# A change to a kernel

A Trainium2 kernel in Tile for eight cores. Each change is traced through the code before it is run; then its result is given, and at the end why.

## The inputs

From the reference program:

~~~python
D_MODEL = 1024
BATCH = 1
SEQ = 512
DEPTH = 2
CHUNK = 64
N_META = 16
Q_BLOCK = 128
EPS = 1e-6
N_BRANCH = 4
CONV_W = D_MODEL // 4
CONV_K = 3
MLSTM_HEADS = 4
MLSTM_HEAD_DIM = D_MODEL // 16
MLSTM_W = MLSTM_HEADS * MLSTM_HEAD_DIM
S5_GROUP_CH = 16
S5_W = D_MODEL // 4
S5_GROUPS = S5_W // S5_GROUP_CH
S5_STATE = 64
S5_DT_MIN = 1e-3
S5_DT_MAX = 1e-1
S5_C_SCALE = 0.5
MLA_HEADS = 8
MLA_NOPE = 64
MLA_ROPE = 32
MLA_V = 64
MLA_Q_LORA = 3 * D_MODEL // 8
MLA_KV_LORA = D_MODEL // 4
ROPE_THETA = 10000.0
MLA_W = MLA_HEADS * MLA_V
BRANCH_WIDTHS = (CONV_W, MLSTM_W, S5_W, MLA_W)
MIX_W = CONV_W + MLSTM_W + S5_W + MLA_W
D_FF = 4 * D_MODEL
IN_SPLITS = (
    N_BRANCH * D_MODEL,
    CONV_W, CONV_W, CONV_W,
    MLSTM_W, MLSTM_W, MLSTM_W, MLSTM_W,
    MLSTM_HEADS, MLSTM_HEADS,
    S5_W,
    MLA_Q_LORA, MLA_KV_LORA, MLA_ROPE,
)
IN_W = sum(IN_SPLITS)
kernel_name = "chunk_causal_gated_hybrid_encoder"
~~~

The reference program's inputs, by name, type and shape, before any split over the cores:

~~~text
x: bfloat16 [1, 512, 1024]
meta: bfloat16 [16, 1024]
norm_gains: bfloat16 [2, 4, 1024]
w_in: bfloat16 [2, 1024, 6824]
conv_w: bfloat16 [2, 3, 256]
mlstm_gate_b: bfloat16 [2, 8]
mlstm_norm: bfloat16 [2, 256]
s5_a_re: bfloat16 [2, 16, 64]
s5_a_im: bfloat16 [2, 16, 64]
s5_log_step: bfloat16 [2, 16]
s5_b_re: bfloat16 [2, 16, 64, 16]
s5_b_im: bfloat16 [2, 16, 64, 16]
s5_c_re: bfloat16 [2, 16, 16, 64]
s5_c_im: bfloat16 [2, 16, 16, 64]
s5_d: bfloat16 [2, 256]
s5_glu: bfloat16 [2, 256, 512]
mla_q_norm: bfloat16 [2, 384]
mla_kv_norm: bfloat16 [2, 256]
mla_w_uq: bfloat16 [2, 384, 768]
mla_w_ukv: bfloat16 [2, 256, 1024]
w_branch: bfloat16 [2, 1280, 1024]
w_out: bfloat16 [2, 1024, 1024]
mlp_w1: bfloat16 [2, 1024, 4096]
mlp_w2: bfloat16 [2, 4096, 1024]
~~~

## The kernel

This version passes the check below. Parts that the changes do not touch are left out, as marked.

~~~python
import numpy as np
import concourse.bass as bass
from concourse import mybir
F32, F16, BF = mybir.dt.float32, mybir.dt.float16, mybir.dt.bfloat16
AF = mybir.ActivationFunctionType
ALU = mybir.AluOpType
AX = mybir.AxisListType
D, T, NM, EPS = 1024, 528, 16, 1e-6
X0 = 496
SC = 96.0 ** -0.5
S5S = 64.0
TWO_PI = 6.2831845
MAGIC = 12582912.0
GROUPS = [list(range(8))]
LNEXP, SINTANH, EXPTANH = "natural_log_exp_and_others", "silu_and_others", "exp_and_others"
OFF_CB, OFF_Q, OFF_K, OFF_V, OFF_O, OFF_IF, OFF_SU, OFF_CQ, OFF_KR = 4096, 4864, 5120, 5376, 5632, 5888, 5896, 6152, 6792
def input_shard_spec():
    c = ("core_a", "core_b", "hbm")
    return {
        "x": (None, c, None), "meta": (c, None), "conv_w": (None, None, c), "mlstm_norm": (None, c),
        "s5_a_re": (None, c, None), "s5_a_im": (None, c, None), "s5_log_step": (None, c),
        "s5_b_re": (None, c, None, None), "s5_b_im": (None, c, None, None),
        "s5_c_re": (None, c, None, None), "s5_c_im": (None, c, None, None), "s5_d": (None, c),
        "mla_w_uq": (None, None, c), "mla_w_ukv": (None, None, c), "w_branch": (None, None, c),
        "mlp_w1": (None, None, c), "mlp_w2": (None, c, None),
    }
# ... lines 27 to 41 left out
    return (qcs.astype(np.float32), np.stack(own).astype(np.float32), sel, np.eye(128, dtype=np.float16),
            np.broadcast_to(np.arange(T, dtype=np.float32), (128, T)).copy())
def kernel(tc, ins, outs):
    nc = tc.nc
    class Ordered:
        def __init__(self, eng):
            self.eng = eng
        def __getattr__(self, name):
            f = getattr(self.eng, name)
            def call(*a, **k):
                return tc.keep_in_program_order(f(*a, **k))
            return call
    V, S, TE, PO, SY = (Ordered(e) for e in (nc.vector, nc.scalar, nc.tensor, nc.gpsimd, nc.sync))
    P = nc.gpsimd
# ... lines 56 to 60 left out
    with ExitStack() as st:
# ... lines 62 to 66 left out
        def big(nm):
            return pp.tile([128, 1024], F32, name=nm, tag="big", bufs=2)
        spare = pp.tile([128, 512], F32, name="spare", tag="spare")
        def warm(n):
            for _ in range(n):
                TE.matmul(spare[:], lhsT=eye[:], rhs=cosT[0][:, 0:512], start=True, stop=True)
        def small(shape, dtype, nm):
            return pp.tile(shape, dtype, name=nm, tag="sm", bufs=3)
        def ctile(shape, dtype, nm):
            return cp.tile(shape, dtype, name=nm, tag=nm)
        def atile(shape, dtype, nm, bufs=1, tag=None):
            return ap_.tile(shape, dtype, name=nm, tag=tag or nm, bufs=bufs)
        def ttile(dtype, nm, bufs=2, shape=(128, T), tag=None):
            return tp_.tile(list(shape), dtype, name=nm, tag=tag or nm, bufs=bufs)
        def act_set(name):
            S.preload_act_table_set(name)
        ACT = S.activation
        def hold_tile(t):
            tc.keep_in_program_order(P.memset(t, 0.0))
        act_set(LNEXP)
# ... lines 87 to 89 left out
        eye = ctile([128, 128], F16, "eye")
# ... lines 91 to 95 left out
        W = [dict(), dict()]
        win = ins["w_in"]
        def rows(ap, kk):
            return ap.rearrange("(k p) c -> p k c", p=128)
        def cols(l, base, n):
            return rows(win[l, :, bass.ds(base, n)], 8)
        def load_L(l):
            w = W[l]
            w["L"] = wp.tile([128, 8, 680], BF, name=f"wl{l}", tag="wl")
            for k in range(0, 8, 4):
                SY.dma_start(out=w["L"][:, k:k + 4, 0:672], in_=rows(win[l, :, OFF_CQ:OFF_CQ + 672], 8)[:, k:k + 4])
            SY.dma_start(out=w["L"][:, :, 672:680], in_=rows(win[l, :, OFF_IF:OFF_IF + 8], 8))
            w["gb"] = wp.tile([66, 8], BF, name=f"gb{l}", tag=f"gb{l}")
            SY.dma_start(out=w["gb"][:], in_=ins["mlstm_gate_b"][l].partition_broadcast(66))
        def load_A(l, hold):
            w = W[l]
            w["A"] = wp.tile([128, 8, 128], BF, name=f"wa{l}", tag=f"wa{l}")
            if hold:
                hold_tile(w["A"][0:1, 0, 0:1])
            for i, o in enumerate((OFF_SU, OFF_CB, OFF_CB + 256, OFF_CB + 512)):
                SY.dma_start(out=w["A"][:, :, 32 * i:32 * i + 32], in_=cols(l, pid * 32 + o, 32))
        def load_C(l):
            w = W[l]
            w["C"] = wp.tile([128, 8, 128], BF, name=f"wc{l}", tag=f"wc{l}")
            other = (pid + 1 - (pid % 2) * 2) * 32
            for i, (b, o) in enumerate(((pid * 32, OFF_O), (other, OFF_O), (pid * 32, OFF_V), (other, OFF_V))):
                SY.dma_start(out=w["C"][:, :, 32 * i:32 * i + 32], in_=cols(l, b + o, 32))
        def load_U(l):
            w = W[l]
            w["UKV"] = wp.tile([128, 2, 128], BF, name=f"ukv{l}", tag=f"ukv{l}")
            SY.dma_start(out=w["UKV"][:], in_=rows(ins["mla_w_ukv"][l], 2))
            w["UQ"] = wp.tile([128, 3, 128], BF, name=f"uq{l}", tag=f"uq{l}")
            uq = ins["mla_w_uq"][l].rearrange("(k p) c -> p k c", p=128)
            SY.dma_start(out=w["UQ"][:, :, 0:96], in_=uq)
            SY.dma_start(out=w["UQ"][:, :, 96:112], in_=uq[:, :, 80:96])
            SY.dma_start(out=w["UQ"][:, :, 112:128], in_=uq[:, :, 64:80])
        def load_B(l):
            w = W[l]
            w["B"] = wp.tile([128, 8, 128], BF, name=f"wb{l}", tag=f"wb{l}")
            head = (pid // 2) * 64
            SY.dma_start(out=w["B"][:, :, 0:64], in_=cols(l, head + OFF_Q, 64))
            SY.dma_start(out=w["B"][:, :, 64:128], in_=cols(l, head + OFF_K, 64))
        def load_G(l, hold):
            w = W[l]
            w["G"] = wp.tile([128, 8, 4, 128], BF, name=f"wg{l}", tag="wg")
            if hold:
                hold_tile(w["G"][0:1, 0, 0, 0:1])
            for b in range(4):
                SY.dma_start(out=w["G"][:, :, b, :], in_=cols(l, pid * 128 + b * 1024, 128))
        def load_br(l, hold):
            w = W[l]
            w["GLU"] = wp.tile([128, 2, 512], BF, name=f"glu{l}", tag="glu")
            w["BR"] = wp.tile([128, 10, 128], BF, name=f"br{l}", tag="br")
            if hold:
                hold_tile(w["GLU"][0:1, 0, 0:1])
            wb = ins["w_branch"][l]
            gl_ = ins["s5_glu"][l].rearrange("(r j c) n -> r j c n", j=2, c=16)
# ... lines 153 to 162 left out
        def load_gr(l, i):
            w = W[l]
            w[f"g{i}"] = wp.tile([66, D], BF, name=f"gr{l}{i}", tag=f"gr{i}")
            SY.dma_start(out=w[f"g{i}"][:], in_=ins["norm_gains"][l, i].partition_broadcast(66))
        def load_O(l, hold):
            w = W[l]
            w["O"] = wp.tile([128, 8, D], BF, name=f"wo{l}", tag="wo")
            if hold:
                hold_tile(w["O"][0:1, 0, 0:1])
            for c in range(2):
                SY.dma_start(out=w["O"][:, :, 512 * c:512 * c + 512], in_=rows(ins["w_out"][l], 8)[:, :, 512 * c:512 * c + 512])
            load_gr(l, 1)
        def load_ff(l, hold):
            w = W[l]
            w["1"] = wp.tile([128, 8, 512], BF, name=f"w1{l}", tag="w1")
            if hold:
                hold_tile(w["1"][0:1, 0, 0:1])
            SY.dma_start(out=w["1"][:], in_=rows(ins["mlp_w1"][l], 8))
            w["2"] = wp.tile([128, 4, D], BF, name=f"w2{l}", tag="w2")
            SY.dma_start(out=w["2"][:], in_=rows(ins["mlp_w2"][l], 4))
            load_gr(l, 3)
# ... lines 184 to 186 left out
        are = ctile([128, 2], BF, "are")
# ... lines 188 to 191 left out
        for g in range(2):
            P.dma_start(out=lst[64 * g:64 * g + 64, :], in_=ins["s5_log_step"][:, g].partition_broadcast(64))
        tau = ttile(F32, "tau_s", 1)
        P.dma_start(out=tau[:], in_=tau_d[:, :])
        epsb = ctile([128, 1], F32, "epsb")
        V.memset(epsb[:], EPS)
        lneps = ctile([64, 1], F32, "lneps")
        V.memset(lneps[:], float(np.log(EPS / 64)))
        b80 = ctile([64, 1], F32, "b80")
        V.memset(b80[:], 80.0)
        ones1 = ctile([128, 1], F32, "ones1")
        V.memset(ones1[:], 1.0)
        neg1 = ctile([1, 1], F32, "neg1")
# ... lines 205 to 220 left out
        V.memset(vv[:], 1.0)
        mv = ctile([128, 5, 128], F16, "mv")
        V.memset(mv[:], 1.0)
        mx = ctile([128, 5], F32, "mx")
        V.memset(mx[:], 0.0)
        SL = atile([128, 6, 66], F16, "SL")
# ... lines 227 to 234 left out
        e32 = ctile([66, 66], F32, "e32")
        V.tensor_copy(e32[:], eye[0:66, 0:66])
        def collect(dst, src, stream=None, **kw):
            with tc.collective(replica_groups=GROUPS, shared_outs=[dst], sems=1, stream=stream) as cc:
                (recv,) = cc.sems
                inc = cc.remote_dma_broadcast_einops(dst, src, remote_sem=recv, **kw)
                cc.wait_inc(recv, inc, acquire=[dst])
        def mm(nm_, m, terms, meta=True, wide=False):
            ps = big(nm_) if meta or wide else small([128, 512], F32, nm_)
            n = len(terms)
            for i, (lt, rx, rm) in enumerate(terms):
                ox = ps[0:m, 512:1024] if meta else ps[0:m, 0:512]
                if len(rx.shape) == 3:
                    ox = ox.rearrange("p (r t) -> p r t", r=rx.shape[1])
                TE.matmul(ox, lhsT=lt, rhs=rx, start=i == 0, stop=i == n - 1)
                if meta:
                    om = ps[0:m, X0:512]
                    if len(rm.shape) == 3:
                        om = om.rearrange("p (r t) -> p r t", r=rm.shape[1])
                    TE.matmul(om, lhsT=lt, rhs=rm, start=i == 0, stop=i == n - 1)
            return ps[:, X0:1024] if meta else ps[:, :]
        def tt(o, a, b, op, e=V):
            e.tensor_tensor(o, a, b, op)
        def rstd(rs, s0, s1, eps):
            t_ = ttile(F32, "sse", 2, (66, 1))
            n = rs.shape[0]
            V.tensor_scalar(t_[0:n], s0, eps, None, ALU.add)
            ACT(rs, s1, AF.Ln, bias=t_[0:n])
            ACT(rs, rs, AF.Exp, scale=-0.5)
        gTs = []
        def make_gT():
            gps = small([128, 74], F16, "gps")
            g16 = ctile([74, 128], F16, "g16")
            V.tensor_copy(g16[:], gain[:])
            TE.transpose(gps[:, 0:74], g16[:], eye[0:74, 0:74])
            gT = ctile([128, 74], F32, "gT")
            V.tensor_copy(gT[:], gps[:])
            gTs.append(gT)
        def norm_T(n, gc, send, lo=None):
            ssq = ttile(F32, "ssq", 2, (66, 2))
            for c in range(2):
# ... lines 276 to 322 left out
        def col():
            _n[0] += 1
            return sx[:, _n[0] - 1, :]
# ... lines 326 to 329 left out
        phs = [[ttile(F32, f"ph{l}{i}", 1, tag=(("bb", "na"), ("nM", "rt"))[l][i]) for i in range(2)] for l in range(2)]
# ... lines 331 to 346 left out
        def s5_phase(l, e):
            a, b = phs[l]
            e.tensor_scalar(a[:], tau[:], ur[:, l:l + 1], None, ALU.mult)
            e.tensor_scalar(b[:], a[:], MAGIC, MAGIC, ALU.add, ALU.subtract)
            e.tensor_tensor(b[:], a[:], b[:], ALU.subtract)
            c_ = ttile(F32, "phc", 1, tag="yc")
            e.tensor_scalar(c_[:], b[:], 0.25, None, ALU.add)
            e.tensor_scalar(a[:], c_[:], MAGIC, MAGIC, ALU.add, ALU.subtract)
            e.tensor_tensor(a[:], c_[:], a[:], ALU.subtract)
        def s5_sin0():
            ACT(sth, ur, AF.Sin, scale=TWO_PI)
            ACT(cth, t2, AF.Sin, scale=TWO_PI)
        def s5_sin(l):
            ACT(sinT[l][:], phs[l][1][:], AF.Sin, scale=TWO_PI)
            ACT(cosT[l][:], phs[l][0][:], AF.Sin, scale=TWO_PI)
        BT = ctile([32, 2, 2, 128], F16, "BT")
        CT = ctile([128, 2, 3, 32], F16, "CT")
        DG = ctile([32, 2, 32], F16, "DG")
        DC = ctile([32, 2, 3, 32], F16, "DC")
# ... lines 366 to 370 left out
        def s5_loads():
            SY.dma_start(out=bre[:], in_=ins["s5_b_re"][:, :, :, :].rearrange("l g p h -> (g p) l h"))
            SY.dma_start(out=bim[:], in_=ins["s5_b_im"][:, :, :, :].rearrange("l g p h -> (g p) l h"))
            for g in range(2):
                for i, nm in enumerate(("s5_c_re", "s5_c_im")):
                    SY.dma_start(out=cbk[16 * g:16 * g + 16, :, i, 64 * g:64 * g + 64],
                                in_=ins[nm][:, g].rearrange("l h p -> h l p"))
            SY.dma_start(out=sd[:], in_=ins["s5_d"][:, :].rearrange("l c -> c l"))
            SY.dma_start(out=cw[:], in_=ins["conv_w"][:, :, :].rearrange("l k c -> c l k"))
            SY.dma_start(out=mng[:], in_=ins["mlstm_norm"][:, :].rearrange("l c -> c l"))
        def f32c(src, nm):
            return ctile(list(src.shape), F32, nm)
# ... lines 383 to 385 left out
        def s5_b():
            e = V
            V.reciprocal(den, den)
            V.tensor_scalar(den, den, S5S, None, ALU.mult)
            tt(lbr, mag, cth, ALU.mult, e)
            e.tensor_scalar(lbr, lbr, -1.0, None, ALU.add)
            tt(lbi, mag, sth, ALU.mult, e)
            tt(ta, lbr, arf, ALU.mult, e)
            tt(tb, lbi, aif, ALU.mult, e)
            tt(ta, ta, tb, ALU.add, e)
            tt(zr_, ta, den, ALU.mult, e)
            tt(tc_, lbi, arf, ALU.mult, e)
            tt(td, lbr, aif, ALU.mult, e)
            tt(tc_, tc_, td, ALU.subtract, e)
            tt(zi_, tc_, den, ALU.mult, e)
            tw2 = ctile([128, 2, 16], F32, "tw2")
            def bc(z):
                return z.unsqueeze(2).to_broadcast([128, 2, 16])
            for i, (za, zb, op) in enumerate(((zr_, zi_, ALU.subtract), (zi_, zr_, ALU.add))):
                tt(tw[:], bre[:], bc(za), ALU.mult, e)
                tt(tw2[:], bim[:], bc(zb), ALU.mult, e)
                for g in range(2):
                    ps = slice(64 * g, 64 * g + 64)
                    tt(bbk[ps, :, i, 16 * g:16 * g + 16], tw[ps], tw2[ps], op, e)
        def s5_c():
            V.tensor_copy(sdf[:], sd[:])
            V.tensor_copy(cwf[:], cw[:])
            for l in range(2):
                for i in range(3):
                    V.tensor_scalar(DC[:, l, i, :], eye[0:32, 0:32], cwf[:, l, i:i + 1], None, ALU.mult)
            V.tensor_copy(mngf[:], mng[:])
            V.tensor_scalar(cbh[:], cbk[:], 1.0 / S5S, None, ALU.mult)
            for l in range(2):
                V.tensor_scalar(DG[:, l, :], eye[0:32, 0:32], sdf[:, l:l + 1], None, ALU.mult)
        def s5_c1():
            for l in range(2):
                cps = small([128, 64], F16, "cps")
                for i in range(2):
                    TE.transpose(cps[:, 32 * i:32 * i + 32], cbh[:, l, i, :], eye[0:32, 0:32])
                V.tensor_copy(CT[:, l, 0, :], cps[:, 0:32])
                V.tensor_scalar(CT[:, l, 1, :], cps[:, 0:32], -1.0, None, ALU.mult)
                V.tensor_scalar(CT[:, l, 2, :], cps[:, 32:64], -1.0, None, ALU.mult)
        def s5_d():
            for l in range(2):
                bp = small([32, 256], F16, "bp")
                for i in range(2):
                    TE.transpose(bp[:, 128 * i:128 * i + 128], bbk[:, l, i, :], eye[:])
                V.tensor_copy(BT[:, l, :, :], bp[:].rearrange("p (a b) -> p a b", a=2))
        qcs = ctile([128, T], F32, "qcs_s")
        sel = ctile([40, 256], F16, "sel_s")
        for l in range(2):
# ... lines 437 to 445 left out
            qT, kT = ttile(F16, "qT", 1, (98, T)), ttile(F16, "kT", 1, (98, T))
# ... lines 447 to 467 left out
            def g1(wt):
                return [(wt[:, k, :], G1[:, :, k, 0:64], G1[:, :, k, 64:66]) for k in range(8)]
            def gl(lt, s0, n, rows_=128):
                return [(lt[:, s, :], GL[0:rows_, :, s0 + s, 0:64], GL[0:rows_, :, s0 + s, 64:66]) for s in range(n)]
            psA = mm("psA", 128, g1(w["A"])) if not first else None
            LD = F32 if first else F16
# ... lines 474 to 502 left out
            for i in (1, 0):
                V.tensor_scalar(dq[i][:], idl[:], lss[:, i:i + 1], None, ALU.mult)
            lps = small([128, 6, 66], F32, "lps")
            TE.matmul(lps[0:40, 5, :], lhsT=lat[:, 640:680], rhs=idl[:], start=True, stop=True)
            for k in (3, 4, 0, 1, 2):
# ... lines 508 to 512 left out
            GL = atile([128, 8, 6, 66], F16, "GL")
            collect(GL[:], SL[:], repeat="R p k f -> S p R k f")
            if first:
                psA = mm("psA", 128, g1(w["A"]))
            SA = ttile(F16, "SA", 1)
            ACT(SA[:], psA, AF.Copy)
            if first:
                load_br(0, True)
                load_O(0, False)
# ... lines 522 to 527 left out
            YS = atile([64, T], F16, "YS")
            YM = atile([32, T], F16, "YM")
            YB = atile([64, T], F16, "YB")
            co, si = cosT[l], sinT[l]
            bu = []
            def emit_bu():
                for i in range(2):
                    ps = mm("bu", 128, [(BT[:, l, i, :], SA[0:32, NM:T], SA[0:32, 0:NM])])
                    b_ = ttile(F16, f"bu{i}", 1)
                    ACT(b_[:], ps, AF.Copy)
                    bu.append(b_)
            p1, p2, p3, p4 = (ttile(F16, f"p{i}", 1) for i in range(4))
            rs_ = []
            mb = mag[:, l:l + 1].to_broadcast([128, T])
            def emit_z(i):
                z = ttile(F16, ("zi", "zr")[i], 1)
                V.tensor_tensor_scan(z[:], mb, (p3, p1)[i][:], 0.0, ALU.mult, ALU.add)
                rs_.append(z)
            def emit_p(e):
                tt(p3[:], bu[1][:], co[:], ALU.mult, e)
                tt(p4[:], bu[0][:], si[:], ALU.mult, e)
                tt(p3[:], p3[:], p4[:], ALU.subtract, e)
                if not first:
                    emit_z(0)
                tt(p1[:], bu[0][:], co[:], ALU.mult)
                tt(p2[:], bu[1][:], si[:], ALU.mult)
                tt(p1[:], p1[:], p2[:], ALU.add)
            def emit_r():
                zi, zr = rs_
                r1, r2, r3, r4 = (ttile(F16, f"p{i}", 1) for i in range(4))
                tt(r2[:], zi[:], si[:], ALU.mult, PO)
                tt(r4[:], zi[:], co[:], ALU.mult, PO)
                tt(r1[:], zr[:], co[:], ALU.mult)
                tt(r3[:], zr[:], si[:], ALU.mult)
                rs_.extend((r1, r2, r3, r4))
            GS = atile([128, 4, T], F16, "GS")
            def emit_psy():
                r1, r2, r3, r4 = rs_[2:]
                psyx = small([128, 512], F32, "psyx")
                psym = small([128, 16], F32, "psym")
                yt = [(CT[:, l, i, :], r_[:, NM:T], r_[:, 0:NM]) for i, r_ in ((0, r1), (2, r3), (1, r2), (2, r4))]
                yt.insert(0, (DG[:, l, :], SA[0:32, NM:T], SA[0:32, 0:NM]))
                for i, (lt, rx, rm) in enumerate(yt):
                    TE.matmul(psyx[0:32, :], lhsT=lt, rhs=rx, start=i == 0, stop=i == 4)
                    TE.matmul(psym[0:32, :], lhsT=lt, rhs=rm, start=i == 0, stop=i == 4)
                ACT(YS[32:64, NM:T], psyx[0:32, :], AF.Copy, scale=0.5)
                ACT(YS[32:64, 0:NM], psym[0:32, :], AF.Copy, scale=0.5)
                collect(GS[:], YS[:], repeat="R (j c) f -> S (R c) j f", sizes=dict(j=4, c=16))
            tg = {}
            class Fill:
                def __init__(self, b):
                    self.b, self.k = b, 0
                def step(self, n):
                    for _ in range(n):
                        k = self.k
                        TE.matmul(spare.rearrange("p (r t) -> p r t", r=8), lhsT=w["G"][:, k, self.b, :], rhs=G1[:, :, k, 0:64], start=k == 0, stop=k == 7)
                        self.k += 1
                def finish(self, fn=AF.Copy, sc_=1.0):
                    assert self.k == 8
                    g_ = ttile(F16, f"tg{self.b}", 1)
                    if mt:
                        psM = small([128, 16], F32, "psfm")
                        for k in range(8):
                            TE.matmul(psM.rearrange("p (r t) -> p r t", r=8), lhsT=w["G"][:, k, self.b, :], rhs=G1[:, :, k, 64:66], start=k == 0, stop=k == 7)
                    ACT(g_[:, NM:T], spare[:], fn, scale=sc_)
                    if mt:
                        ACT(g_[:, 0:NM], psM[:], fn, scale=sc_)
                    tg[self.b] = g_
            def gate(b, fn=AF.Copy, sc_=1.0):
                psx = small([128, 512], F32, "psgx")
                psM = small([128, 16], F32, "psgm") if mt else None
                for k in range(8):
                    lt = w["G"][:, k, b, :]
                    TE.matmul(psx.rearrange("p (r t) -> p r t", r=8), lhsT=lt, rhs=G1[:, :, k, 0:64], start=k == 0, stop=k == 7)
                    if mt:
                        TE.matmul(psM.rearrange("p (r t) -> p r t", r=8), lhsT=lt, rhs=G1[:, :, k, 64:66], start=k == 0, stop=k == 7)
                g_ = ttile(F16, f"tg{b}", 1)
                ACT(g_[:, NM:T], psx[:], fn, scale=sc_)
                if mt:
                    ACT(g_[:, 0:NM], psM[:], fn, scale=sc_)
                tg[b] = g_
            if first:
                s5_b()
                s5_c()
            up = ttile(F16, "up", 1, (32, T + 2))
            V.memset(up[:, 0:2], 0.0)
            tt(up[:, 2:T + 2], SA[64:96, :], SA[96:128, :], ALU.mult)
            if not first:
                emit_bu()
            if not first:
                emit_p(V)
            psC = mm("psC", 128, g1(w["C"]))
            sg = ttile(F32, "sg", 1, (64, T), tag="sg")
            vT = ttile(F16, "vT", 1, (64, T))
            ACT(sg[:], psC[0:64], AF.Relu, bias=b80[:])
            ACT(vT[:], psC[64:128], AF.Copy)
            psV = mm("psV", 32, [(DC[:, l, i, :], up[:, NM + i:T + i], up[:, i:NM + i]) for i in range(3)])
            tt(YS[0:32, :], psV[0:32], SA[32:64, :], ALU.mult)
            if first:
                s5_c1()
                s5_d()
            psk = mm("psk", 128, gl(w["UKV"], 3, 2))
            ACT(kT[0:64, :], psk[0:64], AF.Copy)
            kvT = ttile(F16, "kvT", 1, (64, T))
            ACT(kvT[:], psk[64:128], AF.Copy)
            V.tensor_copy(kT[64:96, NM:T].rearrange("p (r t) -> p r t", r=8), GL[0:32, :, 5, 0:64])
            V.tensor_copy(kT[64:96, 0:NM].rearrange("p (r t) -> p r t", r=8), GL[0:32, :, 5, 64:66])
            psq = mm("psq", 128, gl(w["UQ"], 0, 3))
            rt = ttile(F32, "rt", 1)
            tt(rt[64:128, :], psq[64:128], qcs[64:128, :], ALU.mult)
            tt(qT[64:96, :], rt[64:96, :], rt[96:128, :], ALU.add)
            ACT(qT[0:64, :], psq[0:64], AF.Copy, scale=SC)
            fA, fB = Fill(0), Fill(3)
            fA.step(3)
            if first:
                emit_bu()
            psl = mm("psl", 128, [(sel[:, 128:256], GL[0:40, :, 5, 0:64], GL[0:40, :, 5, 64:66])])
            vps = small([128, 320], F16, "vps")
            for j in range(4):
                TE.transpose(vps[:, 64 * j:64 * j + 64], kvT[:, NM + 128 * j:NM + 128 * j + 128], eye[0:64, 0:64])
            TE.transpose(vps[0:16, 256:320], kvT[:, 0:16], eye[0:64, 0:64])
            ACT(vv[:, 0:4, 0:64], vps[:, 0:256].rearrange("p (j c) -> p j c", j=4), AF.Copy)
            ACT(vv[0:16, 4, 0:64], vps[0:16, 256:320], AF.Copy)
            fA.step(4)
            if first:
                emit_p(PO)
            ACT(sg[:], sg[:], AF.Exp, scale=-1.0, bias=b80[:])
            ACT(sg[:], sg[:], AF.Ln, bias=1.0)
            ACT(sg[:], sg[:], AF.Exp, scale=-1.0)
            psm = small([128, 5, 16], F32, "psm")
            for i in range(5):
                nq = 16 if i == 4 else 128
                qs = qT[0:96, 0:16] if i == 4 else qT[0:96, NM + 128 * i:NM + 128 * i + 128]
                TE.matmul(psm[0:nq, i, :], lhsT=qs, rhs=kT[0:96, 0:NM], start=True, stop=True)
            V.tensor_reduce(mx[:, 0:4], psm[:, 0:4, :], AX.X, ALU.max, negate=True)
            V.tensor_reduce(mx[0:16, 4:5], psm[0:16, 4, :], AX.X, ALU.max, negate=True)
            mxx = ttile(F32, "mxx", 1, (128, 4))
            for i in range(4):
                nk = 128 * (i + 1)
                pss = small([128, 512], F32, "pss")
                TE.matmul(pss[:, 0:nk], lhsT=qT[0:96, NM + 128 * i:NM + 128 * i + 128], rhs=kT[0:96, NM:NM + nk], start=True, stop=False)
                TE.matmul(pss[:, nk - 64:nk], lhsT=mrow[:], rhs=mneg[:], start=False, stop=True)
                V.tensor_reduce(mxx[:, i:i + 1], pss[:, 0:nk], AX.X, ALU.max, negate=True)
            tt(mx[:, 0:4], mx[:, 0:4], mxx[:], ALU.min)
            mxh = ttile(BF, "mxh", 1, (128, 5, 2))
            V.tensor_copy(mxh[:, :, 0], mx[:])
            tt(mxh[:, :, 1], mx[:], mxh[:, :, 0], ALU.subtract)
            psB = big("psB")
            def b_part(ks):
                for k in ks:
                    TE.matmul(psB[:, 512:1024].rearrange("p (r t) -> p r t", r=8), lhsT=w["B"][:, k, :], rhs=G1[:, :, k, 0:64], start=k == 0, stop=k == 7)
                    TE.matmul(psB[:, X0:512].rearrange("p (r t) -> p r t", r=8), lhsT=w["B"][:, k, :], rhs=G1[:, :, k, 64:66], start=k == 0, stop=k == 7)
            fA.step(1)
            fA.finish()
            b_part(range(0, 5))
            psrx = small([128, 512], F32, "psrx")
            psrm = small([128, 16], F32, "psrm")
            for i in range(4):
                TE.matmul(psrx[0:2, 128 * i:128 * i + 128], lhsT=mxh[:, i, :], rhs=eye[:], start=True, stop=True)
            TE.matmul(psrm[0:2, :], lhsT=mxh[0:16, 4, :], rhs=eye[0:16, 0:16], start=True, stop=True)
            ACT(qT[96:98, NM:T], psrx[0:2, :], AF.Copy)
            ACT(qT[96:98, 0:NM], psrm[0:2, :], AF.Copy)
            b_part(range(5, 8))
            bb = ttile(F32, "bb", 1)
            V.tensor_tensor_scan(bb[:], ones1[:].to_broadcast([128, T]), psl, 0.0, ALU.mult, ALU.add)
            psi = mm("psi", 128, [(sel[:, 0:128], GL[0:40, :, 5, 0:64], GL[0:40, :, 5, 64:66])])
            na = ttile(F32, "na", 1)
            tt(na[:], bb[:], psi, ALU.subtract)
            ndm = ttile(F32, "ndm", 1, (16, 16))
            nd = ttile(F32, "nd", 1, (128, 4, 128), tag="yc")
            ac = ttile(F32, "ac", 1, (128, 5))
            tt(nd[:], na[:, NM:T].rearrange("p (j t) -> p j t", j=4), eye[:].unsqueeze(1).to_broadcast([128, 4, 128]), ALU.mult, PO)
            tt(ndm[:], na[0:16, 0:16], eye[0:16, 0:16], ALU.mult, PO)
            nM = ttile(F32, "nM", 1)
            V.tensor_tensor_scan(nM[:], na[:], na[:], 0.0, ALU.min, ALU.min)
            V.tensor_reduce(ac[:, 0:4], nd[:], AX.X, ALU.add, negate=True)
            V.tensor_reduce(ac[0:16, 4:5], ndm[:], AX.X, ALU.add, negate=True)
            em = ttile(F32, "em", 1, (64, T))
            if first:
                emit_z(0)
            emit_z(1)
            pstm = small([128, 512], F32, "pstm")
            TE.matmul(pstm[0:16, 0:16], lhsT=kT[:, 0:NM], rhs=qT[:, 0:NM], start=True, stop=True)
            pstx = small([128, 512], F32, "pstx")
            TE.matmul(pstx[0:16, :], lhsT=kT[:, 0:NM], rhs=qT[:, NM:T], start=True, stop=True)
            pm = ttile(F16, "pm", 1, (16, T))
            ACT(pm[:, 0:NM], pstm[0:16, 0:16], AF.Exp)
            ACT(pm[:, NM:T], pstx[0:16, :], AF.Exp)
            mq, mk = ttile(F16, "mq", 1, (64, T)), ttile(F16, "mk", 1, (64, T))
            pv = []
            for j in range(4):
                n = 512 - 128 * j
                stj = small([128, 512], F32, "stj")
                TE.matmul(stj[:, 0:n], lhsT=kT[:, NM + 128 * j:NM + 128 * j + 128], rhs=qT[:, NM + 128 * j:T], start=True, stop=False)
                TE.matmul(stj[:, 0:64], lhsT=mcol[:], rhs=mneg[:], start=False, stop=True)
                pt = ttile(F16, "pt", 4, (128, 512))
                ACT(pt[:, 0:n], stj[:, 0:n], AF.Exp)
                pv.append(pt)
                if j in (1, 2):
                    fB.step(2)
                    ACT((mq, mk)[j - 1][:], psB[64 * j - 64:64 * j, X0:1024], AF.Copy, scale=(0.125, 1.0)[j - 1])
            wjs = {}
            def w_exp(j):
                nr = 16 if j == 4 else 128
                r0 = 0 if j == 4 else NM + 128 * j
                wj = ttile(F16, "wj", 4)
                ACT(wj[0:nr, 0:T - r0], nM[0:nr, r0:T], AF.Exp, bias=ac[0:nr, j:j + 1])
                wjs[j] = wj
            sc = {}
            def m_score(j):
                if j == 4:
                    pss = big("mss")
                    TE.matmul(pss[0:16, X0:512], lhsT=mk[:, 0:16], rhs=mq[:, 0:16], start=True, stop=True)
                    TE.matmul(pss[0:16, 512:1024], lhsT=mk[:, 0:16], rhs=mq[:, NM:T], start=True, stop=True)
                    sc[j] = pss[0:16, X0:1024]
                else:
                    r0 = NM + 128 * j
                    pss = small([128, 512], F32, "mss1")
                    TE.matmul(pss[:, 0:T - r0], lhsT=mk[:, r0:r0 + 128], rhs=mq[:, r0:T], start=True, stop=True)
                    sc[j] = pss[:, 0:T - r0]
            pjs = {}
            def m_w(j):
                nr = 16 if j == 4 else 128
                n = T if j == 4 else 512 - 128 * j
                wj = wjs[j]
                tt(wj[0:nr, 0:nr], wj[0:nr, 0:nr], tri[0:nr, 0:nr], ALU.min)
                pj = ttile(F16, "pj", 2)
                tt(pj[0:nr, 0:n], sc[j], wj[0:nr, 0:n], ALU.mult)
                pjs[j] = pj
            mvp = small([128, 320], F16, "mvp")
            TE.transpose(mvp[0:16, 256:320], vT[:, 0:16], eye[0:64, 0:64])
            for j in range(4):
                TE.transpose(mvp[:, 64 * j:64 * j + 64], vT[:, NM + 128 * j:NM + 128 * j + 128], eye[0:64, 0:64])
            ACT(mv[:, 0:4, 0:64], mvp[:, 0:256].rearrange("p (j c) -> p j c", j=4), AF.Copy)
            ACT(mv[0:16, 4, 0:64], mvp[0:16, 256:320], AF.Copy)
            fB.step(2)
            w_exp(4)
            w_exp(0)
            m_score(4)
            m_score(0)
            pso = big("pso")
            TE.matmul(pso[:, 512:1024], lhsT=vv[0:16, 4, :], rhs=pm[:, NM:T], start=True, stop=False)
            TE.matmul(pso[:, X0:512], lhsT=vv[0:16, 4, :], rhs=pm[:, 0:NM], start=True, stop=True)
            for j in range(4):
                TE.matmul(pso[:, 512 + 128 * j:1024], lhsT=vv[:, j, :], rhs=pv[j][:, 0:512 - 128 * j], start=False, stop=j == 3)
            m_w(4)
            m_w(0)
            emit_r()
            tt(em[:], nM[0:64, :], bb[0:64, :], ALU.subtract)
            rc = ttile(F32, "rc", 1, (64, T), tag="rt")
            ACT(rc[:], pso[64:128, X0:1024], AF.Ln)
            w_exp(1)
            ACT(rc[:], rc[:], AF.Exp, scale=-1.0)
            psn = big("psn")
            def m_acc(j):
                if j == 4:
                    TE.matmul(psn[:, X0:512], lhsT=mv[0:16, 4, :], rhs=pjs[4][0:16, 0:16], start=True, stop=True)
                    TE.matmul(psn[:, 512:1024], lhsT=mv[0:16, 4, :], rhs=pjs[4][0:16, NM:T], start=True, stop=False)
                else:
                    TE.matmul(psn[:, 512 + 128 * j:1024], lhsT=mv[:, j, :], rhs=pjs[j][:, 0:512 - 128 * j], start=False, stop=j == 3)
            m_score(1)
            m_acc(4)
            m_acc(0)
            m_score(2)
            fB.step(2)
            w_exp(2)
            m_w(1)
            w_exp(3)
            m_score(3)
            m_w(2)
            m_acc(1)
            m_w(3)
            ACT(em[:], em[:], AF.Exp, scale=2.0, bias=lneps[0:64])
            m_acc(2)
            m_acc(3)
            GB = atile([128, 4, T], F16, "GB")
            tt(YB[:], pso[0:64, X0:1024], rc[:], ALU.mult)
            collect(GB[:], YB[:], repeat="R (j c) f -> S (R c) j f", sizes=dict(j=4, c=16))
            d2 = ttile(F32, "d2", 1, (64, T), tag="na")
            ACT(d2[:], psn[64:128, X0:1024], AF.Square, scale=(EPS / 64) ** 0.5)
            hh = ttile(F32, "hh", 1, (64, T))
            tt(hh[:], psn[0:64, X0:1024], sg[:], ALU.mult)
            e2 = ttile(BF, "e2", 1, (64, T), tag="vT")
            tt(e2[:], d2[:], em[:], ALU.max)
            h2 = ttile(BF, "h2", 1, (64, T), tag="kvT")
            ACT(h2[:], hh[:], AF.Square, scale=0.125)
            emit_psy()
            pn = mm("pn", 64, [(ones64[:], h2[:, NM:T], h2[:, 0:NM]), (ones64[:], e2[:, NM:T], e2[:, 0:NM])])
            rsm = ttile(F32, "rsm", 1, (32, T), tag="yc")
            ACT(rsm[:], pn[0:32], AF.Ln)
            ACT(rsm[:], rsm[:], AF.Exp, scale=-0.5)
            act_set(SINTANH if first else EXPTANH)
            ACT(tg[0][:, x_lo:], tg[0][:, x_lo:], AF.Tanh, scale=0.5)
            fB.finish(AF.Tanh, 0.5)
            V.scalar_tensor_tensor(YM[:], hh[0:32, :], mngf[:, l:l + 1], rsm[:], ALU.mult, ALU.mult)
            if first:
                s5_phase(1, V)
            GY = atile([128, 2, T], F16, "GY")
            collect(GY[:], YM[:], stream="m", repeat="R (j c) f -> S (R c) j f", sizes=dict(j=2, c=16))
            def act(t):
                return (t[:, NM:T], t[:, 0:NM])
            ys = []
            br_in = {0: (0, [GS[:, 0, :], GS[:, 1, :]]), 1: (2, [GY[:, 0, :], GY[:, 1, :]]), 2: (4, ys),
                     3: (6, [GB[:, j, :] for j in range(4)])}
            acc = []
            MG = atile([128, 8, nt], F16, f"MG{l}", tag="MG")
            def branch(b):
                s0, ins_ = br_in[b]
                ps = mm("psb", 128, [(w["BR"][:, s0 + i, :],) + act(t_) for i, t_ in enumerate(ins_)], meta=mt)
                pb = ttile(F16, f"pb{b}", 1, tag=("bu0", "bu1", "zr", "zi")[b])
                V.scalar_tensor_tensor(pb[:, x_lo:], tg[b][:, x_lo:], 1.0, ps, ALU.add, ALU.mult)
                if len(acc) == 3:
                    a_ = acc[-1]
                    tt(MG[:, :, 0:64], pb[:, NM:T].rearrange("p (s t) -> p s t", s=8), a_[:, NM:T].rearrange("p (s t) -> p s t", s=8), ALU.add)
                    if mt:
                        tt(MG[:, :, 64:66], pb[:, 0:NM].rearrange("p (s t) -> p s t", s=8), a_[:, 0:NM].rearrange("p (s t) -> p s t", s=8), ALU.add)
                elif acc:
                    tt(pb[:, x_lo:], pb[:, x_lo:], acc[-1][:, x_lo:], ALU.add)
                acc.append(pb)
            gate(2, AF.Tanh, 0.5)
            branch(3)
            gate(1, AF.Tanh, 0.5)
            branch(0)
            for m in range(2):
                pg = mm("pgg", 128, [(w["GLU"][:, j, 256 + 128 * m:384 + 128 * m],) + act(GS[:, 2 + j, :]) for j in range(2)], meta=mt)
                pa = mm("pga", 128, [(w["GLU"][:, j, 128 * m:128 * m + 128],) + act(GS[:, 2 + j, :]) for j in range(2)], meta=mt)
                gg = ttile(F16, "gg", 2, tag="pj")
                ACT(gg[:, x_lo:], pg, AF.Tanh)
                y_ = ttile(F16, f"ys{m}", 1, tag=("mq", "mk")[m])
                V.scalar_tensor_tensor(y_[:, x_lo:], gg[:, x_lo:], 1.0, pa, ALU.add, ALU.mult)
                ys.append(y_)
            if first:
                s5_sin(1)
            act_set(LNEXP)
            branch(1)
            branch(2)
            GM = atile([128, 8, nt], F16, f"GM{l}", tag="GM")
            collect(GM[:], MG[:], rearrange="R p S f -> S p R f")
            warm(8)
            if first:
                load_G(1, True)
                load_br(1, False)
            po = [small([128, 512], F32, f"po{c}") for c in range(2)]
            for c in range(2):
                for k in range(8):
# ... lines 873 to 877 left out
            collect(G2[:], S2[:], repeat="R p k f -> S p R k f")
            warm(9)
            if first:
                load_O(1, True)
            H1 = [ttile(F16, f"H1{m}", 1, tag=f"p{m}") for m in range(4)]
            for m in range(4):
                ps = mm("ps1", 128, [(w["1"][:, k, 128 * m:128 * m + 128], G2[:, :, k, 0:64], G2[:, :, k, 64:66] if mt else None) for k in range(8)], meta=mt)
                rl = ttile(F16, "rl", 4, tag="wj")
                ACT(rl[:, x_lo:], ps, AF.Relu)
                V.tensor_tensor(H1[m][:, x_lo:], rl[:, x_lo:], rl[:, x_lo:], ALU.mult)
            GP = []
            for hf in range(2):
                P2 = atile([128, 8, 4, nt], F16, f"P2{l}{hf}", tag=("GS", "GB")[hf])
                for m in range(4):
                    mc = 512 * hf + 128 * m
                    ps = mm("ps2", 128, [(w["2"][:, k, mc:mc + 128],) + act(H1[k]) for k in range(4)], meta=mt)
                    src = ps[:, NM - x_lo:].rearrange("p (s t) -> p s t", s=8)
                    if m % 2:
                        V.tensor_copy(P2[:, :, m, 0:64], src)
                    else:
                        ACT(P2[:, :, m, 0:64], src, AF.Copy)
                    if mt:
                        V.tensor_copy(P2[:, :, m, 64:66], ps[:, 0:NM].rearrange("p (s t) -> p s t", s=8))
                G_ = atile([128, 8, 4, nt], F16, f"GP{l}{hf}", tag=("GL", "GP1")[hf])
# ... lines 902 to 910 left out
        HO = [wp.tile([64, 8, 512], BF, name=f"HO{c}", tag=("w1", "w2")[c]) for c in range(2)]
        for c in range(2):
            cs = slice(512 * c, 512 * c + 512)
            ho = ttile(BF, f"ho{c}", 1, (64, 512), tag=("nM", "bb")[c])
# ... lines 915 to 918 left out
~~~

## The check

Each version is built for the chip and then run in the instruction-level simulator with its race detector on. The run must end, and the outputs must be finite and agree with the reference within bounds. A version can fail by a data race, a semaphore race, a deadlock, NaN or inf, wrong values, a read of memory that it has not written, or a refusal by the build. The simulator fills memory that was never written with NaN and refuses most reads of bytes that still belong to an earlier tile. Tile gives a tile its slot at its first write; tiles of one tag take their slots in the order in which the code first writes them, while other ready work may be reordered; a deadlock over slots is found when the kernel is built.

## Change 1, to the kernel above

~~~diff
--- before.py
+++ after.py
@@ -195,6 +195,7 @@
         P.dma_start(out=tau[:], in_=tau_d[:, :])
         epsb = ctile([128, 1], F32, "epsb")
         V.memset(epsb[:], EPS)
+        nop = ctile([1, 1], F32, "nop")
         lneps = ctile([64, 1], F32, "lneps")
         V.memset(lneps[:], float(np.log(EPS / 64)))
         b80 = ctile([64, 1], F32, "b80")
@@ -549,29 +550,39 @@
                 tt(p3[:], p3[:], p4[:], ALU.subtract, e)
                 if not first:
                     emit_z(0)
+                    emit_r2()
                 tt(p1[:], bu[0][:], co[:], ALU.mult)
                 tt(p2[:], bu[1][:], si[:], ALU.mult)
                 tt(p1[:], p1[:], p2[:], ALU.add)
-            def emit_r():
-                zi, zr = rs_
-                r1, r2, r3, r4 = (ttile(F16, f"p{i}", 1) for i in range(4))
+            def emit_r2():
+                r2, r4 = (ttile(F16, f"p{i}", 1) for i in (1, 3))
+                zi = rs_[0]
                 tt(r2[:], zi[:], si[:], ALU.mult, PO)
                 tt(r4[:], zi[:], co[:], ALU.mult, PO)
+                rr[2], rr[4] = r2, r4
+            def emit_r1():
+                r1, r3 = (ttile(F16, f"p{i}", 1) for i in (0, 2))
+                zr = rs_[1]
                 tt(r1[:], zr[:], co[:], ALU.mult)
                 tt(r3[:], zr[:], si[:], ALU.mult)
-                rs_.extend((r1, r2, r3, r4))
+                rr[1], rr[3] = r1, r3
+            rr = {}
             GS = atile([128, 4, T], F16, "GS")
-            def emit_psy():
-                r1, r2, r3, r4 = rs_[2:]
+            psy = []
+            def psy_mm():
                 psyx = small([128, 512], F32, "psyx")
-                psym = small([128, 16], F32, "psym")
-                yt = [(CT[:, l, i, :], r_[:, NM:T], r_[:, 0:NM]) for i, r_ in ((0, r1), (2, r3), (1, r2), (2, r4))]
+                psym = small([128, 16], F32, "psym") if mt else None
+                yt = [(CT[:, l, i, :], r_[:, NM:T], r_[:, 0:NM]) for i, r_ in ((0, rr[1]), (2, rr[3]), (1, rr[2]), (2, rr[4]))]
                 yt.insert(0, (DG[:, l, :], SA[0:32, NM:T], SA[0:32, 0:NM]))
                 for i, (lt, rx, rm) in enumerate(yt):
                     TE.matmul(psyx[0:32, :], lhsT=lt, rhs=rx, start=i == 0, stop=i == 4)
-                    TE.matmul(psym[0:32, :], lhsT=lt, rhs=rm, start=i == 0, stop=i == 4)
-                ACT(YS[32:64, NM:T], psyx[0:32, :], AF.Copy, scale=0.5)
-                ACT(YS[32:64, 0:NM], psym[0:32, :], AF.Copy, scale=0.5)
+                    if mt:
+                        TE.matmul(psym[0:32, :], lhsT=lt, rhs=rm, start=i == 0, stop=i == 4)
+                psy.extend((psyx, psym))
+            def psy_out():
+                ACT(YS[32:64, NM:T], psy[0][0:32, :], AF.Copy, scale=0.5)
+                if mt:
+                    ACT(YS[32:64, 0:NM], psy[1][0:32, :], AF.Copy, scale=0.5)
                 collect(GS[:], YS[:], repeat="R (j c) f -> S (R c) j f", sizes=dict(j=4, c=16))
             tg = {}
             class Fill:
@@ -593,7 +604,7 @@
                     if mt:
                         ACT(g_[:, 0:NM], psM[:], fn, scale=sc_)
                     tg[self.b] = g_
-            def gate(b, fn=AF.Copy, sc_=1.0):
+            def gate_mm(b):
                 psx = small([128, 512], F32, "psgx")
                 psM = small([128, 16], F32, "psgm") if mt else None
                 for k in range(8):
@@ -601,17 +612,24 @@
                     TE.matmul(psx.rearrange("p (r t) -> p r t", r=8), lhsT=lt, rhs=G1[:, :, k, 0:64], start=k == 0, stop=k == 7)
                     if mt:
                         TE.matmul(psM.rearrange("p (r t) -> p r t", r=8), lhsT=lt, rhs=G1[:, :, k, 64:66], start=k == 0, stop=k == 7)
+                return b, psx, psM
+            def gate_tanh(g):
+                b, psx, psM = g
                 g_ = ttile(F16, f"tg{b}", 1)
-                ACT(g_[:, NM:T], psx[:], fn, scale=sc_)
+                ACT(g_[:, NM:T], psx[:], AF.Tanh, scale=0.5)
                 if mt:
-                    ACT(g_[:, 0:NM], psM[:], fn, scale=sc_)
+                    ACT(g_[:, 0:NM], psM[:], AF.Tanh, scale=0.5)
                 tg[b] = g_
             if first:
                 s5_b()
+                up = ttile(F16, "up", 1, (32, T + 2))
+                V.memset(up[:, 0:2], 0.0)
+                tt(up[:, 2:T + 2], SA[64:96, :], SA[96:128, :], ALU.mult)
                 s5_c()
-            up = ttile(F16, "up", 1, (32, T + 2))
-            V.memset(up[:, 0:2], 0.0)
-            tt(up[:, 2:T + 2], SA[64:96, :], SA[96:128, :], ALU.mult)
+            else:
+                up = ttile(F16, "up", 1, (32, T + 2))
+                V.memset(up[:, 0:2], 0.0)
+                tt(up[:, 2:T + 2], SA[64:96, :], SA[96:128, :], ALU.mult)
             if not first:
                 emit_bu()
             if not first:
@@ -621,11 +639,13 @@
             vT = ttile(F16, "vT", 1, (64, T))
             ACT(sg[:], psC[0:64], AF.Relu, bias=b80[:])
             ACT(vT[:], psC[64:128], AF.Copy)
+            if first:
+                warm(3)
             psV = mm("psV", 32, [(DC[:, l, i, :], up[:, NM + i:T + i], up[:, i:NM + i]) for i in range(3)])
             tt(YS[0:32, :], psV[0:32], SA[32:64, :], ALU.mult)
-            if first:
-                s5_c1()
-                s5_d()
+            if not first:
+                emit_z(1)
+                V.memset(YS[32:64, 0:NM], 0.0)
             psk = mm("psk", 128, gl(w["UKV"], 3, 2))
             ACT(kT[0:64, :], psk[0:64], AF.Copy)
             kvT = ttile(F16, "kvT", 1, (64, T))
@@ -640,6 +660,8 @@
             fA, fB = Fill(0), Fill(3)
             fA.step(3)
             if first:
+                s5_c1()
+                s5_d()
                 emit_bu()
             psl = mm("psl", 128, [(sel[:, 128:256], GL[0:40, :, 5, 0:64], GL[0:40, :, 5, 64:66])])
             vps = small([128, 320], F16, "vps")
@@ -648,7 +670,12 @@
             TE.transpose(vps[0:16, 256:320], kvT[:, 0:16], eye[0:64, 0:64])
             ACT(vv[:, 0:4, 0:64], vps[:, 0:256].rearrange("p (j c) -> p j c", j=4), AF.Copy)
             ACT(vv[0:16, 4, 0:64], vps[0:16, 256:320], AF.Copy)
-            fA.step(4)
+            mvp = small([128, 320], F16, "mvp")
+            TE.transpose(mvp[0:16, 256:320], vT[:, 0:16], eye[0:64, 0:64])
+            for j in range(4):
+                TE.transpose(mvp[:, 64 * j:64 * j + 64], vT[:, NM + 128 * j:NM + 128 * j + 128], eye[0:64, 0:64])
+            ACT(mv[:, 0:4, 0:64], mvp[:, 0:256].rearrange("p (j c) -> p j c", j=4), AF.Copy)
+            ACT(mv[0:16, 4, 0:64], mvp[0:16, 256:320], AF.Copy)
             if first:
                 emit_p(PO)
             ACT(sg[:], sg[:], AF.Exp, scale=-1.0, bias=b80[:])
@@ -667,6 +694,8 @@
                 pss = small([128, 512], F32, "pss")
                 TE.matmul(pss[:, 0:nk], lhsT=qT[0:96, NM + 128 * i:NM + 128 * i + 128], rhs=kT[0:96, NM:NM + nk], start=True, stop=False)
                 TE.matmul(pss[:, nk - 64:nk], lhsT=mrow[:], rhs=mneg[:], start=False, stop=True)
+                if i == 1:
+                    fA.step(2)
                 V.tensor_reduce(mxx[:, i:i + 1], pss[:, 0:nk], AX.X, ALU.max, negate=True)
             tt(mx[:, 0:4], mx[:, 0:4], mxx[:], ALU.min)
             mxh = ttile(BF, "mxh", 1, (128, 5, 2))
@@ -677,9 +706,9 @@
                 for k in ks:
                     TE.matmul(psB[:, 512:1024].rearrange("p (r t) -> p r t", r=8), lhsT=w["B"][:, k, :], rhs=G1[:, :, k, 0:64], start=k == 0, stop=k == 7)
                     TE.matmul(psB[:, X0:512].rearrange("p (r t) -> p r t", r=8), lhsT=w["B"][:, k, :], rhs=G1[:, :, k, 64:66], start=k == 0, stop=k == 7)
-            fA.step(1)
+            fA.step(3)
             fA.finish()
-            b_part(range(0, 5))
+            b_part(range(0, 4))
             psrx = small([128, 512], F32, "psrx")
             psrm = small([128, 16], F32, "psrm")
             for i in range(4):
@@ -687,9 +716,20 @@
             TE.matmul(psrm[0:2, :], lhsT=mxh[0:16, 4, :], rhs=eye[0:16, 0:16], start=True, stop=True)
             ACT(qT[96:98, NM:T], psrx[0:2, :], AF.Copy)
             ACT(qT[96:98, 0:NM], psrm[0:2, :], AF.Copy)
-            b_part(range(5, 8))
+            b_part(range(4, 8))
+            mq, mk = ttile(F16, "mq", 1, (64, T)), ttile(F16, "mk", 1, (64, T))
             bb = ttile(F32, "bb", 1)
             V.tensor_tensor_scan(bb[:], ones1[:].to_broadcast([128, T]), psl, 0.0, ALU.mult, ALU.add)
+            pstm = small([128, 512], F32, "pstm")
+            TE.matmul(pstm[0:16, 0:16], lhsT=kT[:, 0:NM], rhs=qT[:, 0:NM], start=True, stop=True)
+            pstx = small([128, 512], F32, "pstx")
+            TE.matmul(pstx[0:16, :], lhsT=kT[:, 0:NM], rhs=qT[:, NM:T], start=True, stop=True)
+            pm = ttile(F16, "pm", 1, (16, T))
+            ACT(pm[:, 0:NM], pstm[0:16, 0:16], AF.Exp)
+            ACT(pm[:, NM:T], pstx[0:16, :], AF.Exp)
+            if not first:
+                emit_r1()
+            V.tensor_scalar(mq[:], psB[0:64, X0:1024], 0.125, None, ALU.mult)
             psi = mm("psi", 128, [(sel[:, 0:128], GL[0:40, :, 5, 0:64], GL[0:40, :, 5, 64:66])])
             na = ttile(F32, "na", 1)
             tt(na[:], bb[:], psi, ALU.subtract)
@@ -700,20 +740,14 @@
             tt(ndm[:], na[0:16, 0:16], eye[0:16, 0:16], ALU.mult, PO)
             nM = ttile(F32, "nM", 1)
             V.tensor_tensor_scan(nM[:], na[:], na[:], 0.0, ALU.min, ALU.min)
+            em = ttile(F32, "em", 1, (64, T))
+            tt(em[:], nM[0:64, :], bb[0:64, :], ALU.subtract, PO)
             V.tensor_reduce(ac[:, 0:4], nd[:], AX.X, ALU.add, negate=True)
             V.tensor_reduce(ac[0:16, 4:5], ndm[:], AX.X, ALU.add, negate=True)
-            em = ttile(F32, "em", 1, (64, T))
             if first:
                 emit_z(0)
-            emit_z(1)
-            pstm = small([128, 512], F32, "pstm")
-            TE.matmul(pstm[0:16, 0:16], lhsT=kT[:, 0:NM], rhs=qT[:, 0:NM], start=True, stop=True)
-            pstx = small([128, 512], F32, "pstx")
-            TE.matmul(pstx[0:16, :], lhsT=kT[:, 0:NM], rhs=qT[:, NM:T], start=True, stop=True)
-            pm = ttile(F16, "pm", 1, (16, T))
-            ACT(pm[:, 0:NM], pstm[0:16, 0:16], AF.Exp)
-            ACT(pm[:, NM:T], pstx[0:16, :], AF.Exp)
-            mq, mk = ttile(F16, "mq", 1, (64, T)), ttile(F16, "mk", 1, (64, T))
+                emit_z(1)
+                emit_r2()
             pv = []
             for j in range(4):
                 n = 512 - 128 * j
@@ -725,7 +759,8 @@
                 pv.append(pt)
                 if j in (1, 2):
                     fB.step(2)
-                    ACT((mq, mk)[j - 1][:], psB[64 * j - 64:64 * j, X0:1024], AF.Copy, scale=(0.125, 1.0)[j - 1])
+                if j == 2:
+                    ACT(mk[:], psB[64:128, X0:1024], AF.Copy)
             wjs = {}
             def w_exp(j):
                 nr = 16 if j == 4 else 128
@@ -754,12 +789,6 @@
                 pj = ttile(F16, "pj", 2)
                 tt(pj[0:nr, 0:n], sc[j], wj[0:nr, 0:n], ALU.mult)
                 pjs[j] = pj
-            mvp = small([128, 320], F16, "mvp")
-            TE.transpose(mvp[0:16, 256:320], vT[:, 0:16], eye[0:64, 0:64])
-            for j in range(4):
-                TE.transpose(mvp[:, 64 * j:64 * j + 64], vT[:, NM + 128 * j:NM + 128 * j + 128], eye[0:64, 0:64])
-            ACT(mv[:, 0:4, 0:64], mvp[:, 0:256].rearrange("p (j c) -> p j c", j=4), AF.Copy)
-            ACT(mv[0:16, 4, 0:64], mvp[0:16, 256:320], AF.Copy)
             fB.step(2)
             w_exp(4)
             w_exp(0)
@@ -772,8 +801,8 @@
                 TE.matmul(pso[:, 512 + 128 * j:1024], lhsT=vv[:, j, :], rhs=pv[j][:, 0:512 - 128 * j], start=False, stop=j == 3)
             m_w(4)
             m_w(0)
-            emit_r()
-            tt(em[:], nM[0:64, :], bb[0:64, :], ALU.subtract)
+            if first:
+                emit_r1()
             rc = ttile(F32, "rc", 1, (64, T), tag="rt")
             ACT(rc[:], pso[64:128, X0:1024], AF.Ln)
             w_exp(1)
@@ -790,6 +819,8 @@
             m_acc(0)
             m_score(2)
             fB.step(2)
+            if not first:
+                psy_mm()
             w_exp(2)
             m_w(1)
             w_exp(3)
@@ -798,6 +829,8 @@
             m_acc(1)
             m_w(3)
             ACT(em[:], em[:], AF.Exp, scale=2.0, bias=lneps[0:64])
+            if not first:
+                psy_out()
             m_acc(2)
             m_acc(3)
             GB = atile([128, 4, T], F16, "GB")
@@ -811,7 +844,11 @@
             tt(e2[:], d2[:], em[:], ALU.max)
             h2 = ttile(BF, "h2", 1, (64, T), tag="kvT")
             ACT(h2[:], hh[:], AF.Square, scale=0.125)
-            emit_psy()
+            if first:
+                psy_mm()
+                psy_out()
+            else:
+                g2 = gate_mm(2)
             pn = mm("pn", 64, [(ones64[:], h2[:, NM:T], h2[:, 0:NM]), (ones64[:], e2[:, NM:T], e2[:, 0:NM])])
             rsm = ttile(F32, "rsm", 1, (32, T), tag="yc")
             ACT(rsm[:], pn[0:32], AF.Ln)
@@ -822,6 +859,7 @@
             V.scalar_tensor_tensor(YM[:], hh[0:32, :], mngf[:, l:l + 1], rsm[:], ALU.mult, ALU.mult)
             if first:
                 s5_phase(1, V)
+            hold_tile(nop[:])
             GY = atile([128, 2, T], F16, "GY")
             collect(GY[:], YM[:], stream="m", repeat="R (j c) f -> S (R c) j f", sizes=dict(j=2, c=16))
             def act(t):
@@ -844,9 +882,11 @@
                 elif acc:
                     tt(pb[:, x_lo:], pb[:, x_lo:], acc[-1][:, x_lo:], ALU.add)
                 acc.append(pb)
-            gate(2, AF.Tanh, 0.5)
+            if first:
+                g2 = gate_mm(2)
+            gate_tanh(g2)
             branch(3)
-            gate(1, AF.Tanh, 0.5)
+            gate_tanh(gate_mm(1))
             branch(0)
             for m in range(2):
                 pg = mm("pgg", 128, [(w["GLU"][:, j, 256 + 128 * m:384 + 128 * m],) + act(GS[:, 2 + j, :]) for j in range(2)], meta=mt)
~~~

### Trace

1. The hunks, in diff order.
   - `nop`: a new [1,1] F32 constant tile.
   - `emit_p` gains a call to `emit_r2()` in the non-first layer. `emit_r` is split into `emit_r2` (tags `p1`, `p3`, on PO) and `emit_r1` (tags `p0`, `p2`, on V), with results in dict `rr`.
   - `emit_psy` is split into `psy_mm` (tag `sm`) and `psy_out`; the meta part is made conditional on `mt`.
   - `gate` is split into `gate_mm` and `gate_tanh`.
   - `up` comes before `s5_c` when `first`.
   - `warm(3)` is added before `psV`; in the other layer `emit_z(1)` and a memset of `YS[32:64, 0:NM]` follow it.
   - `s5_c1` and `s5_d` move below `fA.step(3)`; the `mvp` block moves up.
   - `fA` steps become 3, 2, 3; `b_part` is split 4/4.
   - `pstm`/`pstx`/`pm` move up; `mq` goes to V; `em` subtraction goes to PO.
   - `emit_r1`, `psy_mm`, `psy_out` and `gate_mm(2)` get layer-dependent places. `hold_tile(nop[:])` precedes the GY collect.

2. `nop`. `hold_tile(nop[:])` memsets it on GpSimd into SBUF, and nothing reads it. Its tag is its own. It closes with no reader.

3. Names in the split. `emit_p` calls `emit_r2`, which is defined after it, and `rr = {}` stands after both definitions. The first call is `emit_p(V)` or `emit_p(PO)`, much later in the layer body, so every name is bound. `rs_[0]` is zi after `emit_z(0)`, and `rs_[1]` is zr after `emit_z(1)`. In layer 1 `emit_z(0)` immediately precedes `emit_r2()`. In layer 0 the order is `emit_z(0)`, `emit_z(1)`, `emit_r2()`, later `emit_r1()`. The indices hold.

4. Slots of tags `p0` to `p3`, layer 0. `p1, p2, p3, p4 = (ttile(F16, f"p{i}", 1) for i in range(4))` maps the variable `p1` to tag `p0`, `p2` to tag `p1`, `p3` to `p2`, `p4` to `p3`, one slot each. `emit_p(PO)` in layer 0 does not call `emit_r2`, so all four are written and combined there. `emit_z(0)` reads variable `p3`, `emit_z(1)` reads variable `p1`. Then `emit_r2` takes tags `p1` and `p3`, whose old tiles (variables `p2`, `p4`) had their last reads in `tt(p1[:], p1[:], p2[:], ...)` and `tt(p3[:], p3[:], p4[:], ...)`. `emit_r1` takes `p0` and `p2` after both scans. Layer 0 closes.

5. The same tags, layer 1. Does `emit_r2` inside `emit_p` find its slots free, and does it leave `emit_p` what it still needs? In code order:
   - `tt(p3[:], ...)` takes tag `p2`; `tt(p4[:], ...)` takes tag `p3`; `tt(p3[:], p3[:], p4[:], ...)` is the last read of variable `p4`.
   - `emit_z(0)` scans variable `p3` into zi.
   - `emit_r2()`: `r2, r4 = (ttile(F16, f"p{i}", 1) for i in (1, 3))`. `tt(r2[:], zi[:], si[:], ALU.mult, PO)` is the first write of r2, tag `p1`. r4, tag `p3`, replaces variable `p4`, which is finished.
   - `tt(p1[:], bu[0][:], co[:], ALU.mult)` takes tag `p0`.
   - `tt(p2[:], bu[1][:], si[:], ALU.mult)` is the first write of variable `p2`, tag `p1`.

6. Variable `p2` was created with `ttile` long before r2, but a slot is given at the first write, not at creation. On tag `p1` the code's first write of r2 precedes that of `p2`, and the tag's first writes keep code order. The layer-0 tenants of tag `p1` (layer-0 r2, then `H1[1]`) are finished by their matmuls, so r2 obtains the only slot. `p2` must then wait for r2's release.

7. When is r2 released? Its only reader is `psy_mm`, through `(1, rr[2])` in `yt`. In layer 1 `psy_mm()` stands after `fB.step(2)` following `m_score(2)`. What does that call need? It reads `rr[1]` and `rr[3]`, written by `emit_r1` from `zr = rs_[1]`; zr is `V.tensor_tensor_scan(z[:], mb, (p3, p1)[i][:], ...)` with i = 1, reading variable `p1`; that value is finished by `tt(p1[:], p1[:], p2[:], ALU.add)`, which reads `p2`. So `p2`'s slot waits on r2's matmul, and the rest of `psy_mm` waits on `p2`.

8. Could r2's matmul run without r1? `yt` order is DG, r1, r3, r2, r4 in one accumulating chain on TE. TE goes through `Ordered`, which keeps program order, so the r2 matmul stays behind the r1 and r3 matmuls. V is kept in program order too, so everything on V after `tt(p2[:], ...)` stalls as well: `psV`'s product into `YS`, `mxx`, the scan `bb`, and `emit_r1`. A second cycle follows the same way: TE reaches `psy_mm` only past `m_acc(0)`, which needs V's `m_w(0)`. Nothing in the printed lines writes `p2` earlier in layer 1, and `bufs=1` comes from the literal third argument. The cycle is closed on every schedule.

9. Remaining places. `Fill(0)`: 3 + 2 + 3 = 8, as `assert self.k == 8` requires. `Fill(3)`: the j = 1 and j = 2 steps, then two more calls of 2, also 8. `b_part` covers 0 to 3 and 4 to 7.

10. `warm(3)` writes `spare` before `fA` begins with `start=k == 0`, so the leftover data is overwritten. `cosT[0]` filled before that point rests on left-out lines, but `emit_p(PO)` needs it in the same layer.

11. `YS` in layer 1: if `mt` is false there, `psy_out` skips columns 0 to 15 and `V.memset(YS[32:64, 0:NM], 0.0)` supplies them before the GS collect. The definition of `mt` is left out.

12. PSUM tag `sm`, three slots, layer 1: `mss1` for 0, 1, 2, then `psyx`, which takes the slot freed by `m_w(0)`. `m_score(3)` takes the one freed by `m_w(1)`, printed before it. `psgx` of `gate_mm(2)` follows `m_w(2)`. `psyx` is freed by `psy_out`. No extra cycle arises here.

13. Tag `big`, two slots: `psl` and `psB` coexist; `bb`'s scan frees `psl` for `psi`; `mss` follows `psi`'s reader `na`, and `pso` follows the `mk` copy out of `psB`. These are freed in code order.

14. Engine legality. `em` on PO reads `nM` and `bb` and writes `em`, all SBUF; the Trainium skill's PSUM page bars only PSUM operands from GpSimd. `mq` on V takes one PSUM input and writes F16 to SBUF, which is allowed.

15. Weighing. The one fault found is on tag `p1` in layer 1: r2 claims the single slot before variable `p2` is first written, and r2's release depends on `p2`. It involves no timing, and slot deadlocks are found while the kernel is built, before any value is computed. The forecast is a deadlock reported by the build.

Verdict before the run: it deadlocks (chance of passing: 3 in 100).

### Result

The version deadlocked.

~~~text
concourse.bass_interp.DeadlockException: Deadlock detected!
Tile p1_1499 (needed by I-1526, InstTensorTensor from kernel.py::52) is waiting for a slot of tag 'p1' (without tag= or offset=, a tile's tag is its name) of pool 'tmp' (bufs=1); all of that tag's slots are held by p1_1521.
Tile psl_1584 (needed by I-1585, InstMatmult from kernel.py::52) is waiting for a slot of tag 'big' of pool 'ps' (bufs=2); all of that tag's slots are held by psV_1549, psq_1570.
If the tiles on a line above must be live at the same time, raise bufs= for their tag or give some of them another tag.
Core 0, ins I-1527, InstTensorTensor from kernel.py::52 deadlocked waiting for instruction I-1526, InstTensorTensor from kernel.py::52 to complete in instruction I-1527
Core 0, ins I-1556, InstTensorTensor from kernel.py::52 deadlocked waiting for instruction I-1527, InstTensorTensor from kernel.py::52 to start in instruction I-1556
Core 0, ins I-1580, InstActivation from kernel.py::52 dead
~~~

## Trying a fix

Steps 5 to 8 found it. `p1_1499` is variable `p2`, needed by I-1526, its first write; `p1_1521` is layer 1's r2. The `psl_1584` line is the stall behind it: V never reads `psV_1549` and `psq_1570`. r2 must follow the last read of `p2`.

~~~diff
--- before.py
+++ after.py
@@ -551,8 +551,9 @@
                 if not first:
                     emit_z(0)
-                    emit_r2()
                 tt(p1[:], bu[0][:], co[:], ALU.mult)
                 tt(p2[:], bu[1][:], si[:], ALU.mult)
                 tt(p1[:], p1[:], p2[:], ALU.add)
+                if not first:
+                    emit_r2()
             def emit_r2():
                 r2, r4 = (ttile(F16, f"p{i}", 1) for i in (1, 3))
~~~

Tag `p1` is now first written by `p2` and then by r2, whose slot is free once the add into `p1` has read `p2`. No tile or byte is added, and `emit_r2` stays inside `emit_p` on PO. The three `sm` and two `big` slots recount without a cycle. What remains is a second fault hidden by the first: the earlier GS collect in layer 1, or the left-out `mt`. Passing is likely. Chance of passing: 85 in 100.

The patched version passed the check.

The run confirms that no deadlock is left and that values and races are clean in the simulator; the patched version was not run on a chip. It cures the fault. It gives up one overlap: r2 and r4 on PO now wait for all three V operations on `p1` and `p2`, though they need only zi. A tag of its own for r2 would keep that overlap but costs SBUF, and was not run.

## Why change 1 failed

Tile gives a slot at first write, and one tag's first writes keep code order, so with `bufs=1` a tile must not be first written ahead of another tile on which its own last reader depends. Before the change the whole of `emit_r` stood after `m_w(0)`, later than `emit_p` and both scans, so every tenant of `p0` to `p3` was finished when r1 to r4 were first written.

On a chip. The build stops while the instructions are being ordered, so no program exists and nothing reaches a chip.

The trace in hindsight. Steps 5 to 8 decided it.

Step 12 says more than the printed lines support in "takes the slot freed by `m_w(0)`": `mss1` for 0 leaves through `m_w(0)`, but `mss1` for 1 and for 2 are first written before `psyx`, so one of them may already hold that slot. Its count also leaves out `psym`, which takes no slot only if `mt` is false in layer 1. Its conclusion, that no slot cycle arises there, is supported by the patched version, which keeps those lines and passes.

The `Fill` count of 8 and the legality of `em` and `mq` stand, also kept by the patched version. Steps 10 and 11 rested partly on left-out lines; that `emit_p(PO)` needs `cosT[0]` does not show it filled for `warm(3)`, which stands earlier in the layer. Step 6's list of the layer-0 tenants of tag `p1` leaves out layer 0's variable `p2`, which is also finished by then, so its conclusion stands.

To carry over. When a product is moved ahead of code that still has to first-write a tile of the same `bufs=1` tag, list that tag's first writes in the new order and check that the earlier tile's last reader does not depend on the later tile.
